# A change to a kernel

A Trainium2 kernel in Tile. Each change is traced through the code before it is run; then its result is given, and at the end why.

## The inputs

From the reference program:

~~~python
D_MODEL = 1024
BATCH = 1
SEQ = 256
DEPTH = 2
CHUNK = 64
HEAD_DIM = 64
EPS = 1e-6
ATTN_HEADS = 8
ATTN_WIDTH = ATTN_HEADS * HEAD_DIM
LEFT_CHUNKS = 8
BAND_CHUNKS = LEFT_CHUNKS + 1
BAND_LEN = BAND_CHUNKS * CHUNK
MAX_REL = 128
REL_TABLE = MAX_REL + CHUNK
SSM_WIDTH = D_MODEL // 4
SSM_GROUP = 16
SSM_GROUPS = SSM_WIDTH // SSM_GROUP
SSM_STATE = 64
DT_MIN = 1e-3
DT_MAX = 1e-1
RET_HEADS = 4
RET_WIDTH = RET_HEADS * HEAD_DIM
ROPE_BASE = 10000.0
MIX_WIDTH = ATTN_WIDTH + SSM_WIDTH + RET_WIDTH
IN_WIDTH = 3 * ATTN_WIDTH + SSM_WIDTH + 4 * RET_WIDTH
N_GROUPS = 4
EXPERTS_PER_GROUP = 8
N_EXPERTS = N_GROUPS * EXPERTS_PER_GROUP
TOP_K = 2
EXPERT_FF = 256
kernel_name = "hybrid_streaming_encoder_hmoe"
~~~

The reference program's inputs, by name, type and shape:

~~~text
x: float32 [1, 256, 1024]
c: float32 [1, 1024]
norm1_g: float32 [2, 1024]
norm2_g: float32 [2, 1024]
w_ada: float32 [2, 1024, 6144]
b_ada: float32 [2, 6144]
w_in: float32 [2, 1024, 2816]
attn_rel_bias: float32 [2, 8, 192]
ssm_a_re: float32 [2, 16, 64]
ssm_a_im: float32 [2, 16, 64]
ssm_log_dt: float32 [2, 16]
ssm_b_re: float32 [2, 16, 64, 16]
ssm_b_im: float32 [2, 16, 64, 16]
ssm_c_re: float32 [2, 16, 16, 64]
ssm_c_im: float32 [2, 16, 16, 64]
ssm_d: float32 [2, 256]
ssm_w_glu: float32 [2, 256, 256]
ssm_b_glu: float32 [2, 256]
ret_gn_g: float32 [2, 256]
w_out: float32 [2, 1024, 1024]
moe_w_group: float32 [2, 1024, 4]
moe_b_group: float32 [2, 4]
moe_w_expert: float32 [2, 1024, 32]
moe_b_expert: float32 [2, 32]
moe_w_gate: float32 [2, 32, 1024, 256]
moe_w_up: float32 [2, 32, 1024, 256]
moe_w_down: float32 [2, 32, 256, 1024]
final_g: float32 [1024]
~~~

## The kernel

This version passes the check below. Parts that the changes do not touch are left out, as marked.

~~~python
import collections
import contextlib
import numpy as np
import concourse.bacc as bacc
import concourse.bass as bass
import concourse.tile as tile
from concourse import mybir
from concourse.bass_utils import run_bass_kernel_spmd
F32 = mybir.dt.float32
F32R = mybir.dt.float32r
BF16 = mybir.dt.bfloat16
I32 = mybir.dt.int32
AF = mybir.ActivationFunctionType
ALU = mybir.AluOpType
AX = mybir.AxisListType
L = 2
S = 256
D = 1024
NE = 32
# ... lines 20 to 31 stand in the diff
        out[n] = (o, o + w)
        o += w
    return out, o
PAR, NPAR = _cols([("bglu", 2), ("dskip", 2), ("gng", 2), ("bre", 256), ("bim", 256), ("cre", 256), ("cim", 256),
                   ("wglu", 512)])
PRB, NPRB = _cols([("rb", 40), ("wr", 320)])
CST, NCST = _cols([("c", 8), ("g1n", 16), ("g2n", 16), ("bada", 96), ("are", 16), ("aim", 16), ("ldt", 16),
                   ("ident", 128), ("tri", 128), ("iota", 64), ("d8", 8), ("cos", 64), ("sin", 64),
                   ("decay", 16), ("fg", 8)])
def body(tc, I, O):
    nc = tc.nc
    V, G, A, PE, SP = nc.vector, nc.gpsimd, nc.scalar, nc.tensor, nc.sync
    with tc.tile_pool(name="cp", bufs=1) as cp, tc.tile_pool(name="ring", bufs=NW) as ring, \
            tc.tile_pool(name="pp", bufs=2, space=bass.MemoryType.PSUM) as pp:
        cnt = [0]
        def nm(s):
            cnt[0] += 1
# ... lines 49 to 55 stand in the diff
        @contextlib.contextmanager
        def phase(name):
            with tc.tile_pool(name=nm(name), bufs=1, reuse_waits="tile") as a, \
                    tc.tile_pool(name=nm(name), bufs=1, reuse_waits="tile") as b:
                now[:] = name, a, b
                yield
        def sb(shape, tag, dt=F32):
            name, a, b = now
            return (a if tag in FIRST[name] else b).tile(shape, dt, name=nm(tag), tag=tag, bufs=BUFS[name].get(tag, 1))
        def tagged(tag):
            return lambda shape, dt=F32: sb(shape, tag, dt)
        b4, b2, y2, b1_ = (tagged(t) for t in ("b4", "b2", "y2", "b1"))
        def big(dt=F32):
            return sb([128, 2048], "big", dt)
# ... lines 70 to 73 left out
        def wload(src, t=None):
            if t is None:
                t = ring.tile([128, 2048], F32, name=nm("w"), tag="w")
            SP.dma_start(t, src)
# ... lines 78 to 81 left out
        def load_win(l, i):
            return ahead.pop((l, i), None) or wload(I["win"][l, i])
# ... lines 84 to 89 left out
        def wslot():
            i = turn[0] % (NW + NW2 + NW3)
            turn[0] += 1
            if i < NW2:
                return sb([128, 2048], "ring2")
            if i < NW2 + NW:
                return ring.tile([128, 2048], F32, name=nm("w"), tag="w")
            return sb([128, 2048], "ring3")
        def load_gu(l, e, h):
            t = wslot()
            src = I["wgu"][l, e, h] if isinstance(e, int) else I["wgu"][l, bass.ds(e, 1), h].rearrange("o p n -> (o p) n")
            SP.dma_start(t, src)
            return t.rearrange("p (k n) -> p k n", k=4)
        def load_wd(l, e):
            t = wslot().rearrange("p (f n) -> p f n", f=2)
            src = I["moe_w_down"][l, e] if isinstance(e, int) else \
                I["moe_w_down"][l, bass.ds(e, 1)].rearrange("o r n -> (o r) n")
            SP.dma_start(t, src.rearrange("(f p) n -> p f n", p=128))
            return t.rearrange("p f (h n) -> p f h n", h=2)
        def part_gu(l, e, k):
            t = y2([128, 512])
# ... lines 111 to 113 left out
        def part_wd(l, e, f, h):
            t = y2([128, 512])
# ... lines 116 to 130 left out
        def C(n):
            return cst[:, CST[n][0]:CST[n][1]]
# ... lines 133 to 139 left out
        ident = C("ident")
# ... lines 141 to 145 left out
        V.tensor_copy(tri_bf, C("tri"))
        th = cp.tile([128, 8], F32, name="cth")
        A.activation(th, C("c"), AF.Tanh, scale=0.5)
        c1 = cp.tile([128, 8], F32, name="cc1")
        V.scalar_tensor_tensor(c1, th, 1.0, C("c"), op0=ALU.add, op1=ALU.mult)
        V.tensor_scalar(c1, c1, 0.5, None, op0=ALU.mult)
        modT = [cp.tile([128, 48], F32, name=f"modT{l}") for l in range(L)]
        def ada_mm(acc, k, w):
            for t in range(4):
                PE.matmul(acc[32 * t:32 * t + 32, :], c1[:, k:k + 1].to_broadcast([128, 32]), w[:, t * 512:(t + 1) * 512],
# ... lines 156 to 162 left out
        def ada_slot(l, j):
# ... lines 164 to 169 left out
            w = ahead.pop((l, "ada", j), None) or load_ada(l, g, k)
# ... lines 171 to 173 left out
        def ada_row(acc):
            row = y2([128, 512])
# ... lines 176 to 178 left out
        def ada_gate(l, g, acc):
            row = y2([128, 512])
            V.tensor_tensor(row, acc, bias_row.pop((l, g)), op=ALU.add)
            gr = gates[l, g] = b4([128, 1024]) if g == 1 else cp.tile([128, 1024], F32, name=nm("gr2"), tag="gr2")
            for h in range(2):
                o = 32 * (2 * g - 2 + h)
                A.dma_start(gr[:, h * 512:(h + 1) * 512], row[o:o + 32, :].unsqueeze(1).to_broadcast([32, 4, 512]))
            return row
        def ada_biased(l, g, row):
            tp = ps("tr")
# ... lines 189 to 193 left out
            tp = ps("tr")
# ... lines 195 to 201 left out
        def along(v, dst, h):
            p = ps("tr")
            for f in range(4):
                col = v[:, h * 4 + f:h * 4 + f + 1]
                PE.matmul(p[:, f * 128:(f + 1) * 128], col.to_broadcast([128, 128]), ident, start=True, stop=True)
            A.activation(dst[:, h * 512:(h + 1) * 512], p, AF.Copy)
# ... lines 208 to 217 left out
        def mean_square(ss):
            v = sb([128, 2], "ssv")
            V.tensor_tensor(v, ss[:, :, 0], ss[:, :, 1], op=ALU.add)
            V.tensor_scalar(v, v, 1.0 / D, EPS, op0=ALU.mult, op1=ALU.add)
# ... lines 222 to 228 left out
        def rms(dst, eng):
            r = rms_scale(dst[:, 0, 0:512])
            V.tensor_scalar(dst[:, 0], x[:, 0], r[:, 0:1], None, op0=ALU.mult)
            if eng is A:
                A.activation(dst[:, 1], x[:, 1], AF.Copy, scale=r[:, 1:2])
            else:
                V.tensor_scalar(dst[:, 1], x[:, 1], r[:, 1:2], None, op0=ALU.mult)
        def round_(dst, src, scale):
            MAGIC = 12582912.0
            V.tensor_scalar(dst, src, scale, MAGIC, op0=ALU.mult, op1=ALU.add)
            V.tensor_scalar(dst, dst, -MAGIC, None, op0=ALU.add)
        LN2H, LN2L = 0.693359375, -2.12194440e-4
        COEF = [1.0 / 5040, 1.0 / 720, 1.0 / 120, 1.0 / 24, 1.0 / 6, 0.5, 1.0]
        def expm1(src, w, tag):
            xx = sb([128, w], tag + "x")
            V.tensor_scalar(xx, src, -87.3, 88.0, op0=ALU.max, op1=ALU.min)
# ... lines 245 to 272 left out
        def mod2pi(dst, src, n):
            round_(n, src, 1.0 / TWO_PI)
            V.scalar_tensor_tensor(dst, n, -C1, src, op0=ALU.mult, op1=ALU.add)
            V.scalar_tensor_tensor(dst, n, -C2, dst, op0=ALU.mult, op1=ALU.add)
            V.scalar_tensor_tensor(dst, n, -C3, dst, op0=ALU.mult, op1=ALU.add)
            V.tensor_scalar(dst, dst, PI, -PI, op0=ALU.min, op1=ALU.max)
        def sincos(sn, cs, ang, half, neg=False):
            A.activation(sn, ang, AF.Sin, scale=(-1.0 if neg else 1.0))
            A.activation(half, ang, AF.Sin, scale=0.5)
            V.tensor_tensor(half, half, half, op=ALU.mult)
            V.tensor_scalar(cs, half, -2.0, 1.0, op0=ALU.mult, op1=ALU.add)
# ... lines 284 to 290 left out
        def s5_prep():
            ldt = C("ldt")
            _, dt = expm1(ldt, 16, "e1")
            live = sb([128, 16], "live")
            V.tensor_scalar(live, ldt, -87.3, None, op0=ALU.is_ge)
            V.tensor_tensor(dt, dt, live, op=ALU.mult)
            zr = sb([128, 16], "zr")
            V.tensor_tensor(zr, C("are"), dt, op=ALU.mult)
            phi = sb([128, 16], "phi")
            V.tensor_tensor(phi, C("aim"), dt, op=ALU.mult)
# ... lines 301 to 316 left out
            V.tensor_tensor(m2, C("are"), C("are"), op=ALU.mult)
            V.tensor_tensor(t, C("aim"), C("aim"), op=ALU.mult)
# ... lines 319 to 321 left out
            V.tensor_tensor(t, nr, C("are"), op=ALU.mult)
            V.tensor_tensor(t2, ni, C("aim"), op=ALU.mult)
            V.tensor_tensor(t, t, t2, op=ALU.add)
            V.tensor_tensor(co_re, t, m2, op=ALU.mult)
            V.tensor_tensor(t, ni, C("are"), op=ALU.mult)
            V.tensor_tensor(t2, nr, C("aim"), op=ALU.mult)
# ... lines 328 to 333 left out
            V.tensor_scalar(t16, C("iota")[:, 0:16], -1.0, None, op0=ALU.add)
            t16 = t16[:, None, :].to_broadcast([128, 16, 16])
            for src, tc_, ts_ in ((ph, fine_c, fine_s), (ph16, crs_c, crs_s)):
                ang = b1_([128, 16, 16])
                red = b1_([128, 16, 16])
                nn = b1_([128, 16, 16])
                V.tensor_tensor(ang, src.unsqueeze(2).to_broadcast([128, 16, 16]), t16, op=ALU.mult)
                mod2pi(red, ang, nn)
                sincos(ts_, tc_, red, nn, neg=True)
        def s5_layer_prep(l):
# ... lines 344 to 346 left out
            cr = co_re[:, l * 8:(l + 1) * 8].unsqueeze(2).to_broadcast([128, 8, 32])
            ci = co_im[:, l * 8:(l + 1) * 8].unsqueeze(2).to_broadcast([128, 8, 32])
            for q in range(2):
                b1 = b1_([128, 8, 32])
                b2 = b1_([128, 8, 32])
                V.tensor_tensor(b1, bre, (cr, ci)[q], op=ALU.mult)
                V.tensor_tensor(b2, bim, (ci, cr)[q], op=ALU.mult)
                V.tensor_tensor(b1, b1, b2, op=(ALU.subtract, ALU.add)[q])
                z = sb([128, 2, 128], "bT")
                p = ps("tr")
                b1f = b1.rearrange("p t c -> p (t c)")
# ... lines 358 to 360 left out
                bt.append(z)
            ncim = b1_([128, 256])
# ... lines 363 to 365 left out
            hg = sb([128, 2], "hgn")
            V.tensor_scalar(hg, Pm(l, "gng"), 0.5, None, op0=ALU.mult)
            return bt, ncim, hb, hg
        def s5(l, prep, uT, yT):
            E_, z_, end = {}, {}, {}
            def tables(st):
                q = l * 8 + st
                E = E_[st] = b2([128, 2, 256])
                t1 = b1_([128, 16, 16])
                t2 = b1_([128, 16, 16])
                fc = fine_c[:, q, None, :].to_broadcast([128, 16, 16])
                fs = fine_s[:, q, None, :].to_broadcast([128, 16, 16])
                gc = crs_c[:, q, :].unsqueeze(2).to_broadcast([128, 16, 16])
                gs = crs_s[:, q, :].unsqueeze(2).to_broadcast([128, 16, 16])
# ... lines 380 to 387 left out
            def inner(st0):
                bus = [ps("sc").rearrange("p (h s) -> p h s", h=2) for _ in range(2)]
# ... lines 390 to 396 left out
            def scan(st, bu):
                q = l * 8 + st
                E = E_.pop(st)
                m1 = b2([128, 2, 256])
                m2 = b2([128, 2, 256])
                V.tensor_tensor(m1, bu, E[:, 0, None, :].to_broadcast([128, 2, 256]), op=ALU.mult)
                V.tensor_tensor(m2, bu, E[:, 1, None, :].to_broadcast([128, 2, 256]), op=ALU.mult)
# ... lines 404 to 406 left out
                r = radius[:, q:q + 1].to_broadcast([128, 256])
                for c in range(2):
                    V.tensor_tensor_scan(w[:, c], r, m1[:, c], 0.0, ALU.mult, ALU.add)
                z1 = b2([128, 2, 256])
                z2 = m1
                V.tensor_tensor(z1, w, E[:, 0, None, :].to_broadcast([128, 2, 256]), op=ALU.mult)
                V.tensor_tensor(z2, w, E[:, 1, None, :].to_broadcast([128, 2, 256]), op=ALU.mult)
# ... lines 414 to 427 left out
            def finish():
                v = b2([128, 2, 256])
# ... lines 430 to 432 left out
                t = b2([128, 2, 256])
# ... lines 434 to 455 left out
        def attention(l, qT, kT, v, bias, yT):
            s_, p_ = {}, {}
            def scores(hp):
                scs = [ps("sc") for _ in range(2)]
                for a, b, q0, k1 in ((0, 256, 128, 256), (256, 384, 0, 128)):
                    for j, sc in enumerate(scs):
                        o = slice(64 * j, 64 * j + 64)
# ... lines 463 to 466 left out
            def softmax(h, sc):
                s = s_[h] = y2([128, 512])
# ... lines 469 to 479 left out
            def turn(h):
                s = s_.pop(h)
                tp = ps("tr")
# ... lines 483 to 485 left out
                pT = p_[h] = y2([128, 512])
                A.activation(pT[:, 0:384], tp[:, 0:384], AF.Copy)
            def mix(hp):
                op = ps("ac")
                pT = [p_.pop(2 * hp + j) for j in range(2)]
                for t in range(2):
                    for j in range(2):
                        o, hc = 64 * j, slice((2 * hp + j) * 64, (2 * hp + j) * 64 + 64)
                        q, k = ((slice(0, 256), slice(0, 256)), (slice(128, 256), slice(256, 384)))[t]
# ... lines 495 to 499 left out
        def retention(prep, qkr, vgr, yT):
            cos = C("cos").rearrange("p (t f) -> p t f", t=2)
            sin = C("sin").rearrange("p (t f) -> p t f", t=2)
            T_ = {}
            def start():
                T_["q"], T_["k"] = (y2([128, 2, 256]) for _ in range(2))
                T_["s"] = [y2([128, 512])[:, 0:384] for _ in range(4)]
            def rope(t):
                a = T_["a", t] = y2([128, 16, 32])
                b = y2([128, 8, 2, 32])
                qv = qkr[:, t].rearrange("p (h f) -> p h f", f=32)
                qv2 = qkr[:, t].rearrange("p (h j f) -> p h j f", j=2, f=32)
                sb8 = sin[:, t, None, :].to_broadcast([128, 8, 32])
                V.tensor_tensor(a, qv, cos[:, t, None, :].to_broadcast([128, 16, 32]), op=ALU.mult)
# ... lines 514 to 518 left out
            def turn(t):
                af = T_.pop(("a", t)).rearrange("p h f -> p (h f)")
                tp = ps("tr")
                for c in range(4):
                    PE.transpose(tp[:, c * 128:(c + 1) * 128], af[:, c * 128:(c + 1) * 128], ident)
                tk = slice(t * 128, (t + 1) * 128)
                for i, n in enumerate("qk"):
                    A.activation(T_[n][:, :, tk], tp[:, i * 256:(i + 1) * 256].rearrange("p (c s) -> p c s", c=2), AF.Copy)
            def scores(c):
                scs = [ps("sc") for _ in range(2)]
                kTr, qTr = T_["k"], T_["q"]
                for a, b, k0, q0 in ((0, 256, 0, 0), (256, 384, 128, 128)):
                    for j, sc in enumerate(scs):
                        o = slice(64 * j, 64 * j + 64)
                        PE.matmul(sc[:, a:b], kTr[o, c, k0:k0 + 128], qTr[o, c, q0:256], start=True, stop=True,
                                  tile_position=(64 * j, 0))
                for j, sc in enumerate(scs):
                    s = T_["s"][2 * c + j]
                    d = [C("decay")[:, t * 8 + 4 + 2 * c + j:][:, 0:1] for t in range(2)]
                    for t in range(2):
                        q = slice(256 * t, 256 * t + 128)
                        V.scalar_tensor_tensor(s[:, q], sc[:, q], d[t], C("tri"), op0=ALU.mult, op1=ALU.mult)
                    A.activation(s[:, 128:256], sc[:, 128:256], AF.Copy, scale=d[0])
            def mix(t):
                sT = T_["s"]
                yp = ps("tr")
                for h in range(4):
                    ye, vc = yp[:, h * 64:(h + 1) * 64], slice(h * 64, (h + 1) * 64)
                    PE.matmul(ye, sT[h][:, t * 128:(t + 1) * 128], vgr[:, 0, vc], start=True, stop=(t == 0))
                    if t:
                        PE.matmul(ye, sT[h][:, 256:384], vgr[:, 1, vc], start=False, stop=True)
                y = b1_([128, 4, 64])
                V.tensor_tensor(y, yp[:, 0:256].rearrange("p (h e) -> p h e", h=4),
                                C("decay")[:, t * 8:t * 8 + 4].unsqueeze(2).to_broadcast([128, 4, 64]), op=ALU.mult)
                mu = sb([128, 4], "rmu")
                V.tensor_reduce(mu, y, axis=AX.X, op=ALU.add)
                V.tensor_scalar(mu, mu, 1.0 / 64, None, op0=ALU.mult)
                V.tensor_tensor(y, y, mu.unsqueeze(2).to_broadcast([128, 4, 64]), op=ALU.subtract)
                sq = b1_([128, 4, 64])
                V.tensor_tensor(sq, y, y, op=ALU.mult)
                var = sb([128, 4], "rvar")
                V.tensor_reduce(var, sq, axis=AX.X, op=ALU.add)
                V.tensor_scalar(var, var, 1.0 / 64, EPS, op0=ALU.mult, op1=ALU.add)
                r = rsqrt(var, 4, "rv")
                V.tensor_tensor(y, y, r.unsqueeze(2).to_broadcast([128, 4, 64]), op=ALU.mult)
                tg = T_["g", t] = b1_([128, 256])
# ... lines 565 to 568 left out
            def out(t):
                tg = T_.pop(("g", t))
                tp = ps("tr")
                for c in range(2):
                    PE.transpose(tp[:, c * 128:(c + 1) * 128], tg[:, c * 128:(c + 1) * 128], ident)
                tk = slice(t * 128, (t + 1) * 128)
# ... lines 575 to 590 left out
        def product(a, get_w, ks, turned, evac, step, banks=None, last=True):
            pt = banks or [ps("mm") for _ in range(2)]
            n = len(ks)
            whs = {}
            def half(i, t):
                k = ks[i]
                first, end = banks is None and i == 0, last and i == n - 1
                if turned:
                    for f in range(2):
                        fs = slice((2 * t + f) * 128, (2 * t + f + 1) * 128)
# ... lines 601 to 603 left out
                else:
                    ts_ = slice(t * 128, (t + 1) * 128)
# ... lines 606 to 610 left out
            for i in range(n):
                whs[i] = split_w(get_w(ks[i]))
                half(i, 0)
                if not last or i < n - 3:
                    half(i, 1)
                elif i == n - 1:
                    done(0)
                    for j in range(n - 3, n):
                        half(j, 1)
# ... lines 620 to 622 left out
        def mixing(l, pre, xn, r4):
            todo = collections.defaultdict(list)
            def at(g, f, *args):
                todo[g].append((f, args))
            def run(g):
                for f, args in todo.pop(g, ()):
                    f(*args)
            with tc.manual_schedule(engines={mybir.EngineType.PE}):
# ... lines 631 to 637 left out
                yT = [big(F32R).rearrange("p (c s) -> p c s", c=8) for _ in range(2)]
# ... lines 639 to 645 left out
                h2 = [early(F32R).rearrange("p (c s) -> p c s", c=8) for _ in range(2)]
                sh, a = mod(l, 0), sb([128, 8], "acol")
                V.scalar_tensor_tensor(a, mod(l, 1), 1.0, Pm(l, "g1n"), op0=ALU.add, op1=ALU.mult)
                for c in range(0, 8, 2):
                    p = ps("tr").rearrange("p (c s) -> p c s", c=2)
# ... lines 651 to 653 left out
                    h = y2([128, 2, 256])
# ... lines 655 to 663 left out
                for k2 in range(4):
                    for k in (0, 1):
                        for f in range(2):
                            fs = slice(k * 256 + f * 128, k * 256 + (f + 1) * 128)
# ... lines 668 to 706 left out
                qT = b4([128, 4, 256])
                kT = b4([128, 4, 256])
                v = b4([128, 2, 512])
                att = {}
                def attend():
                    bias = [sb([128, 1024], "r4").rearrange("p (h k) -> p h k", h=4) for _ in range(2)]
# ... lines 713 to 721 left out
                def to_token(dst):
                    return lambda t, p: A.activation(dst[:, t], p, AF.Copy)
# ... lines 724 to 739 left out
                def out_chunk(k):
                    bank[:] = product(yT, out_w(0), [k], False, None, lambda i: None, banks=list(bank) or None, last=False)
                fill = [(out_chunk, (k,)) for k in (6, 7, 4, 5)]
                def next_fill():
                    if fill:
                        f, args = fill.pop(0)
# ... lines 746 to 755 left out
                def to_x(h):
                    hs = slice(h * 512, (h + 1) * 512)
                    def evac(t, p):
                        tmp = y2([128, 512])
                        V.tensor_tensor(tmp, p, gr1[:, hs], op=ALU.mult)
                        V.tensor_tensor(x[:, t, hs], x[:, t, hs], tmp, op=ALU.add)
# ... lines 762 to 765 left out
                squares.append(ss)
                scr = y2([128, 512])
# ... lines 768 to 772 left out
        def route_prep(l):
# ... lines 774 to 777 left out
            p = ps("tr")
            for k in range(8):
                PE.matmul(p[0:40, 0:1], wr[:, k, :], sh2[:, k:k + 1], start=(k == 0), stop=(k == 7))
            lc = cp.tile([40, 1], F32, name=nm("lc"), tag="lc")
            A.activation(lc, p[0:40, 0:1], AF.Copy)
            V.tensor_tensor(wr, wr, a2.unsqueeze(2).to_broadcast([128, 8, 40]), op=ALU.mult)
            rbs[l] = lc
        def route_bias(l):
            p = ps("tr")
            PE.matmul(p[:, 0:40], rbs[l].to_broadcast([40, 128]), ident[0:40, 0:40], start=True, stop=True)
            V.tensor_tensor(Pm(l, "rb"), Pm(l, "rb"), p[:, 0:40], op=ALU.add)
        def route(l, filler, scaled):
            wr = Pm(l, "wr").rearrange("p (k n) -> p k n", k=8)
# ... lines 791 to 797 stand in the diff
                return p
            def logits(h, t):
                for c in range(4):
                    PE.matmul(pl[:, t * 40:(t + 1) * 40], xT[h, t][:, c * 128:(c + 1) * 128], wr[:, 4 * h + c, :],
                              start=(h + c + t == 0), stop=(h == 1 and c == 3), skip_group_check=True)
            ss = squares.pop()
            scr = y2([128, 512])
            row_squares(ss, 1, 0, scr)
            for h, t in ((0, 0), (0, 1), (1, 0)):
                p = turned(h, t)
                A.activation(xT[h, t], p, AF.Copy)
            logits(0, 0)
            p = turned(1, 1)
            logits(0, 1)
            filler(1)
            scr = y2([128, 512])
# ... lines 814 to 816 left out
            V.tensor_copy(xT[1, 1], p)
# ... lines 818 to 826 left out
            def flat(a):
                return a.rearrange("p n e -> p (n e)")
            def wide(a):
                return a.unsqueeze(2).to_broadcast([128, 10, 8])
            def first_max(src, tag):
                m = sb([128, 10], tag + "m")
                V.tensor_reduce(m, src, axis=AX.X, op=ALU.max)
                at_ = sb([128, 10, 8], tag + "a")
                V.tensor_tensor(at_, src, wide(m), op=ALU.is_equal)
                V.tensor_tensor(at_, at_, C("d8")[:, None, :].to_broadcast([128, 10, 8]), op=ALU.mult)
                f = sb([128, 10], tag + "f")
                V.tensor_reduce(f, at_, axis=AX.X, op=ALU.max)
# ... lines 839 to 845 stand in the diff
            m2, at2, f2 = first_max(ev2, "b")
            def experts_of(a, w):
                return a.rearrange("p (t g) e -> p t g e", t=2)[:, :, 0:4, 0:w]
            o4 = oh1.rearrange("p (t g) e -> p t g e", t=2)[:, :, 4, 0:4].unsqueeze(3).to_broadcast([128, 2, 4, 8])
            at3 = sb([128, 10, 8], "at3")
            V.scalar_tensor_tensor(flat(at3), flat(oh1), 8.0, flat(at2), op0=ALU.mult, op1=ALU.max)
            V.tensor_tensor(experts_of(at3, 8), experts_of(at3, 8), o4, op=ALU.mult)
            mb = sb([128, 2, 32], "mb", dt=BF16)
            V.tensor_tensor(mb.rearrange("p t (g e) -> p t g e", g=4), experts_of(at3, 8),
                            experts_of(f2.unsqueeze(2), 1).to_broadcast([128, 2, 4, 8]), op=ALU.is_ge)
            pq = ps("tr")
            PE.matmul(pq[:, 0:32], tri_bf, mb[:, 0], start=True, stop=True)
            PE.matmul(pq[:, 32:64], ones_bf, mb[:, 0], start=True, stop=False)
            PE.matmul(pq[:, 32:64], tri_bf, mb[:, 1], start=False, stop=True)
            posm = sb([128, 2, 32], "posm")
            V.tensor_tensor(posm, pq[:, 0:64].rearrange("p (t e) -> p t e", t=2), mb, op=ALU.mult)
            cmi = sb([128, 1], "cmi", dt=I32)
# ... lines 863 to 868 stand in the diff
                V.tensor_tensor(ge, lg[:, :, 32:36], m5[:, :, 4:5].to_broadcast([128, 2, 4]), op=ALU.subtract)
                e = sb([128, 2, 5], "ee")
                V.tensor_tensor(e.rearrange("p t g -> p (t g)"), m2, m1, op=ALU.subtract)
                A.activation(ge, ge, AF.Exp)
                A.activation(e, e, AF.Exp)
                gs = sb([128, 2], "gs")
                V.tensor_reduce(gs, ge, axis=AX.X, op=ALU.add)
                w1 = sb([128, 2, 5], "w1")
                V.tensor_scalar(w1, e, 1.0, None, op0=ALU.add)
                V.tensor_tensor(w1, w1, gs.unsqueeze(2).to_broadcast([128, 2, 5]), op=ALU.mult)
# ... lines 879 to 885 stand in the diff
                V.tensor_tensor(flat(both), flat(both), flat(wa), op=ALU.add)
                V.tensor_tensor(comb.rearrange("p t (g e) -> p t g e", g=4), experts_of(both, 8), o4, op=ALU.mult)
            def order():
                pc = ps("ac")
                PE.matmul(pc[:, 0:32], ones_bf, mb[:, 0], start=True, stop=False)
                PE.matmul(pc[:, 0:32], ones_bf, mb[:, 1], start=False, stop=True)
                cnt = sb([128, 32], "cnt")
                V.tensor_copy(cnt, pc[:, 0:32])
# ... lines 894 to 909 stand in the diff
                V.tensor_copy(numi, num)
                posd, comd = sb([128, 2, DYN], "posd"), sb([128, 2, DYN], "comd")
                for t in range(2):
                    sorted_(posd[:, t], posm[:, t, FIX:NE])
                for t in range(2):
                    sorted_(comd[:, t], comb[:, t, FIX:NE])
                V.memset(less, 0.0)
                V.tensor_scalar(less[:, FIX:NE], rank, HEAVY + 0.5, float(CAP - LIGHT), op0=ALU.is_gt, op1=ALU.mult)
                V.tensor_tensor(cnt, cnt, less, op=ALU.add)
                cm = sb([128, 1], "cm")
                V.tensor_reduce(cm, cnt, axis=AX.X, op=ALU.max)
                V.tensor_copy(cmi, cm)
                return numi, posd, comd
            less = sb([128, 32], "less")
            return posm, comb, cmi, r, weights, order, less
        def matrix(D_, at, pos, w):
            n = pos.shape[2]
            for t in range(2):
                V.tensor_tensor(D_[:, t, at:at + n * w].rearrange("p (e s) -> p e s", s=w),
                                C("iota")[:, None, 0:w].to_broadcast([128, n, w]),
                                pos[:, t].unsqueeze(2).to_broadcast([128, n, w]), op=ALU.is_equal)
        def experts(posm, comb, xhi, xlo, a2, sh2, gr2, l, ahead=True, D0=None, between=None, order=None, more=True,
                    late=None):
            hg, Dm = {}, {}
            rounds = []
            if ahead:
                numi, posd, comd = order
                _, num = nc.values_load_multi_w_load_instructions(
                    numi[0:1, :], engines=(mybir.EngineType.SP,), min_val=FIX, max_val=NE - 1,
                    skip_runtime_bounds_check_because="sums of a permutation's 0/1 rows times FIX..NE-1")
                at_ = {"fixed": 0, "heavy": FIX, "light": FIX + HEAVY}
# ... lines 941 to 957 stand in the diff
                gathered(blk, slice(0, rounds[last[blk]][1] + 128), 1)
            def gathered(blk, ss, n):
                pc = {}
                w = ss.stop - ss.start
                for c0 in range(0, 8, n):
                    for i in range(0, 4, 2):
                        for c in range(c0, c0 + n):
                            if i == 0:
                                pc[c] = ps(("tr", "ac")[c // 2 % 2])[:, 0:w]
                            cs = slice(c * 128, (c + 1) * 128)
                            for t in range(2):
                                PE.matmul(pc[c], (xlo if i else xhi)[:, t, cs], Dm[blk][:, t, ss],
# ... lines 970 to 976 stand in the diff
                        else:
                            V.tensor_scalar(h, pc[c], a2[:, c:c + 1], sh2[:, c:c + 1], op0=ALU.mult, op1=ALU.add)
            def slots(r):
                blk, po, w, _, cmb, es = rounds[r]
                Dc = b1_([128, 2, 128])
                for t in range(2):
                    G.tensor_tensor(Dc[:, t].rearrange("p (e s) -> p e s", s=w),
                                    Dm[blk][:, t, po:po + 128].bitcast(F32).rearrange("p (e s) -> p e s", s=w),
                                    cmb[:, t].unsqueeze(2).to_broadcast([128, len(es), w]), op=ALU.mult)
                tp = ps("tr")
                for t in range(2):
# ... lines 988 to 1006 stand in the diff
                    PE.matmul(gu[o:o + w, :], hg[blk, k][:, po + o:po + o + w],
                              ws[k // 4][j][:, k % 4] if ahead else part_gu(l, es[j], k),
                              start=(k == 0), stop=(k == 7), tile_position=(0, o))
                si = b1_([128, 256])
                A.activation(si, gu[:, 0:256], AF.Silu)
                act = b1_([128, 256])
                V.scalar_tensor_tensor(act, gu[:, 256:512], cw, si, op0=ALU.mult, op1=ALU.mult)
                return act
            def turned(act):
                tq = ps("mm")
                for f in range(2):
                    PE.transpose(tq[:, f * 128:(f + 1) * 128], act[:, f * 128:(f + 1) * 128], ident)
                aT = b1_([128, 256])
                A.activation(aT, tq[:, 0:256], AF.Copy)
                return aT
            def down(r, aT):
# ... lines 1023 to 1029 stand in the diff
                    PE.matmul(yp[h][o:o + w, :], aT[:, f * 128 + o:f * 128 + o + w],
                              wd[j][:, f, h] if ahead else part_wd(l, es[j], f, h),
                              start=(f == 0), stop=(f == 1), tile_position=(0, o))
                return yp
            def outputs(yp, end=False):
                out = []
                for h in range(2):
                    y = y2([128, 512]) if end else sb([128, 512], "y")
                    V.tensor_tensor(y, yp[h], gr2[:, h * 512:(h + 1) * 512], op=ALU.mult)
                    if end:
                        out.append((y, None))
                        continue
                    yh = y2([128, 512], F32R)
                    A.activation(yh, y, AF.Copy)
                    yl = y2([128, 512], F32R)
                    V.tensor_tensor(yl, y, yh.bitcast(F32), op=ALU.subtract)
                    out.append((yh, yl))
                return out
            def scatter(sT, ys):
                for h, (yh, yl) in enumerate(ys):
                    hs = slice(h * 512, (h + 1) * 512)
                    for t in range(2):
                        p = ps(("ac", "tr")[h])
                        to = sT[:, t * 128:(t + 1) * 128]
                        if yl is None:
                            PE.matmul(p, to.bitcast(F32), yh, start=True, stop=True)
                        else:
                            PE.matmul(p, to, yh, start=True, stop=False)
                            PE.matmul(p, to, yl, start=False, stop=True)
# ... lines 1059 to 1066 stand in the diff
            sTs, ys, aT = {}, {}, {}
            def downs(r, end=False):
                ys[r] = outputs(down(r, aT.pop(r)), end)
            def scatters(n):
                for r in sorted(ys)[:len(ys) - n]:
                    scatter(sTs.pop(r), ys.pop(r))
            def run(rs):
                with tc.manual_schedule(engines={mybir.EngineType.PE}):
                    for r in rs:
                        blk, po, _, _, _, es = rounds[r]
                        if r == 0:
                            Dm[0] = D0
                            gathered(0, slice(0, 256), 4)
                        elif po == 0:
                            for q in list(aT):
                                downs(q)
                            scatters(1)
# ... lines 1084 to 1091 stand in the diff
                        aT[r] = turned(act)
                        if late and r == len(rounds) - 2:
                            late()
                        if len(es) == 4:
                            downs(r, r == len(rounds) - 1)
                            scatters(1)
# ... lines 1098 to 1106 stand in the diff
            gr2 = gates[l, 2]
            turn[0] = 0
            nxt = [(k, load_ada(l + 1, 0, k, wslot())) for k in range(8)] if more else []
            acc = ps("ac") if more else None
            def filler(n):
                for k, w in nxt[:n]:
                    ada_mm(acc, k, w)
                    if k == 7:
                        ada_finish(l + 1, 0, ada_row(acc))
                del nxt[:n]
            sh2, a2 = mod(l, 3), a2s[l]
            xhi = big(F32R).rearrange("p (t d) -> p t d", t=2)
            xlo = big(F32R).rearrange("p (t d) -> p t d", t=2)
            def scaled(r):
                for t in range(2):
                    for h in range(2):
                        hs = slice(h * 512, (h + 1) * 512)
                        if t and h:
                            G.tensor_scalar(xhi[:, t, hs], x[:, t, hs], r[:, t:t + 1], None, op0=ALU.mult)
                        else:
# ... lines 1127 to 1146 stand in the diff
                        experts(posr, comb, xhi, xlo, a2, sh2, gr2, l, ahead=False)
            fg = []
            def late():
                fg.append(big())
                for h in range(2):
                    along(cst[:, CST["fg"][0]:CST["fg"][1]], fg[0], h)
            experts(posm, comb, xhi, xlo, a2, sh2, gr2, l, D0=D0, between=overflow, order=ordered, more=more,
                    late=None if more else late)
            if not more:
                final(fg[0])
            if more:
                fetch(l + 1)
        def final(fg):
            out = O["out"].rearrange("o (t p) d -> p (o t) d", p=128)
            o = big().rearrange("p (t d) -> p t d", t=2)
            ss = sb([128, 2, 2], "ss")
            scr = y2([128, 512])
# ... lines 1164 to 1169 left out
            for t in range(2):
                for h in (1, 0):
                    hs = slice(h * 512, (h + 1) * 512)
# ... lines 1173 to 1183 left out
        for l in range(L):
            more = l + 1 < L
            with phase("mix"):
                xn = early().rearrange("p (t d) -> p t d", t=2)
                r4 = [sb([128, 2, 512], "r4") for _ in range(2)]
# ... lines 1189 to 1193 left out
            with phase("moe"):
                moe(l, more)
            if more:
                load_prb(l + 1, SP)
def _constants():
# ... lines 1199 to 1206 left out
    decay = np.concatenate([0.125 * np.exp(lg * tok), np.exp(-lg * tok)], axis=2).astype(f)
    out = {
        "ident": np.eye(128, dtype=f), "tri": (p[:, None] <= p[None, :]).astype(f),
        "iota": np.broadcast_to(np.arange(1, CAP + 1, dtype=f), (128, CAP)),
# ... lines 1211 to 1215 left out
def prepare(inp):
# ... lines 1217 to 1236 left out
    for l in range(L):
        wr = np.concatenate([inp["moe_w_expert"][l], inp["moe_w_group"][l], np.zeros((D, 4), f)], axis=1)
# ... lines 1239 to 1242 left out
        for n, src, perm in (("bre", "ssm_b_re", (0, 1, 2)), ("bim", "ssm_b_im", (0, 1, 2)),
                             ("cre", "ssm_c_re", (0, 2, 1)), ("cim", "ssm_c_im", (0, 2, 1))):
            a = inp[src][l].transpose(perm).reshape(8, 2, 64, 16)
# ... lines 1246 to 1268 left out
    bias = np.stack([rb[:, :, off], rb[:, :, dia]], axis=2)
    bias = np.ascontiguousarray(bias.transpose(0, 3, 1, 2, 4)).reshape(L, 128, 2048)
    badar = np.repeat(inp["b_ada"].reshape(L, 3, 4, 1, 512)[:, 1:], 32, axis=3).reshape(L, 2, 128, 512)
# ... lines 1272 to 1276 left out
def kernel(**inputs):
    arrays = prepare(inputs)
    nc = bacc.Bacc("TRN2", target_bir_lowering=False, num_devices=1, dynamic_dma_scratch_size=1024)
    I = {}
    feed = {}
    for n, a in arrays.items():
        a = np.ascontiguousarray(a)
        feed[f"in_{n}_dram"] = a
        I[n] = nc.dram_tensor(f"in_{n}_dram", a.shape, mybir.dt.from_np(a.dtype), kind="ExternalInput").ap()
    O = {"out": nc.dram_tensor("out_0_dram", (1, S, D), F32, kind="ExternalOutput").ap()}
# ... lines 1287 to 1290 left out
~~~

## The check

Each version is built for the chip and then run in the instruction-level simulator with its race detector on. The run must end, and the outputs must be finite and agree with the reference within bounds. A version can fail by a data race, a semaphore race, a deadlock, NaN or inf, wrong values, a read of memory that it has not written, or a refusal by the build. The simulator fills memory that was never written with NaN and refuses most reads of bytes that still belong to an earlier tile. Tile gives a tile its slot at its first write; tiles of one tag take their slots in the order in which the code first writes them, while other ready work may be reordered; a deadlock over slots is found when the kernel is built.

## Change 1, to the kernel above

~~~diff
--- before.py
+++ after.py
@@ -20,12 +20,13 @@
 CAP = 64
 FIX, HEAVY, LIGHT = 6, 6, 32
 DYN = NE - FIX
+HALF = 3
 ORDER = ["fixed"] * 3 + ["light", "heavy"] * 3 + ["light"] * 2
 EPS = 1e-6
 PRIO = 200
 NW = 7
 NW2 = 8
-NW3 = 2
+NW3 = 4
 def _cols(spec):
     out, o = {}, 0
     for n, w in spec:
@@ -49,7 +50,7 @@
             return f"{s}_{cnt[0]}"
         BUFS = {"mix": {"early": 3, "b2": 13, "bT": 2, "r4": 2, "big": 2, "b4": 4, "y2": 8, "b1": 6, "wh": 5,
                         "mx": 4, "smx": 4},
-                "moe": {"ring2": NW2, "ring3": NW3, "big": 2, "b4": 1, "b2": 8, "y2": 4, "b1": 8, "cw": 3},
+                "moe": {"ring2": NW2, "ring3": NW3, "big": 2, "D": 2, "hg": 8, "y2": 4, "b1": 4, "sT": 3, "cw": 3},
                 "prep": {"b1": 4}}
         FIRST = {"mix": {"early", "par", "b2", "bT", "uT", "r4"}, "moe": {"ring2"}, "prep": set()}
         now = []
@@ -791,7 +792,7 @@
             xT = {}
             pl = ps("sc")
             def turned(h, t):
-                xT[h, t] = b2([128, 512])
+                xT[h, t] = y2([128, 512])
                 p = ps("tr")
                 for c in range(4):
                     PE.transpose(p[:, c * 128:(c + 1) * 128], x[:, t, (4 * h + c) * 128:(4 * h + c + 1) * 128], ident)
@@ -839,7 +840,7 @@
                 return m, at_, f
             ev = lg.rearrange("p t (g e) -> p (t g) e", e=8)
             m1, at1, f1 = first_max(ev, "a")
-            oh1, oh2 = sb([128, 10, 8], "oh1"), sb([128, 10, 8], "oh2")
+            oh1 = sb([128, 10, 8], "oh1")
             V.tensor_tensor(oh1, at1, wide(f1), op=ALU.is_equal)
             ev2 = sb([128, 10, 8], "ev2")
             V.scalar_tensor_tensor(flat(ev2), flat(oh1), -1e30, flat(ev), op0=ALU.mult, op1=ALU.add)
@@ -863,6 +864,7 @@
             comb = sb([128, 2, 32], "comb")
             filler(2)
             def weights():
+                oh2 = sb([128, 10, 8], "aa")
                 V.tensor_tensor(oh2, at2, wide(f2), op=ALU.is_equal)
                 m5 = m1.rearrange("p (t g) -> p t g", t=2)
                 ge = sb([128, 2, 4], "ge")
@@ -879,7 +881,7 @@
                 V.reciprocal(w1, w1)
                 w2 = sb([128, 2, 5], "w2")
                 V.tensor_tensor(w2, w1, e, op=ALU.mult)
-                wa, both = sb([128, 10, 8], "wa"), sb([128, 10, 8], "both")
+                wa, both = sb([128, 10, 8], "ev2"), sb([128, 10, 8], "at3")
                 for o, oh, w in ((wa, oh1, w1), (both, oh2, w2)):
                     V.tensor_tensor(o, oh, w.rearrange("p t g -> p (t g)").unsqueeze(2).to_broadcast([128, 10, 8]),
                                     op=ALU.mult)
@@ -894,16 +896,24 @@
                 own = C("iota")[:, FIX - 1:NE - 1]
                 key = sb([128, DYN], "key")
                 V.scalar_tensor_tensor(key, cnt[:, FIX:NE], 64.0, own, op0=ALU.mult, op1=ALU.subtract)
-                sq = [128, DYN, DYN]
-                tmp, oh = sb(sq, "sqa"), sb(sq, "sqb")
+                H = DYN // 2
+                sq = [128, H, DYN]
+                def square():
+                    return y2([128, 512])[:, 0:H * DYN].rearrange("p (a b) -> p a b", a=H)
+                halves = [slice(0, H), slice(H, DYN)]
+                tmp, ohs = square(), [square() for _ in halves]
                 rank = sb([128, DYN], "rank")
-                V.tensor_tensor(tmp, key[:, None, :].to_broadcast(sq), key.unsqueeze(2).to_broadcast(sq), op=ALU.is_ge)
-                V.tensor_reduce(rank, tmp, axis=AX.X, op=ALU.add)
-                V.tensor_tensor(oh, C("iota")[:, 0:DYN].unsqueeze(2).to_broadcast(sq),
-                                rank[:, None, :].to_broadcast(sq), op=ALU.is_equal)
+                for hv in halves:
+                    V.tensor_tensor(tmp, key[:, None, :].to_broadcast(sq), key[:, hv].unsqueeze(2).to_broadcast(sq),
+                                    op=ALU.is_ge)
+                    V.tensor_reduce(rank[:, hv], tmp, axis=AX.X, op=ALU.add)
+                for hv, oh in zip(halves, ohs):
+                    V.tensor_tensor(oh, C("iota")[:, hv].unsqueeze(2).to_broadcast(sq),
+                                    rank[:, None, :].to_broadcast(sq), op=ALU.is_equal)
                 def sorted_(dst, src):
-                    V.tensor_tensor(tmp, oh, src[:, None, :].to_broadcast(sq), op=ALU.mult)
-                    V.tensor_reduce(dst, tmp, axis=AX.X, op=ALU.add)
+                    for hv, oh in zip(halves, ohs):
+                        V.tensor_tensor(tmp, oh, src[:, None, :].to_broadcast(sq), op=ALU.mult)
+                        V.tensor_reduce(dst[:, hv], tmp, axis=AX.X, op=ALU.add)
                 num = sb([128, DYN], "num")
                 sorted_(num, own)
                 numi = sb([128, DYN], "numi", dt=I32)
@@ -941,17 +951,17 @@
                 for r, kind in enumerate(ORDER):
                     i, n, w = at_[kind], *((4, LIGHT) if kind == "light" else (2, CAP))
                     at_[kind] += n
-                    blk, po = (0, r) if i < FIX else (1 + (r - FIX // 2) // 4, (r - FIX // 2) % 4)
+                    blk, po = r // 2, r % 2
                     j = slice(i - FIX, i - FIX + n) if i >= FIX else slice(i, i + n)
                     pos, cmb = (posd[:, :, j], comd[:, :, j]) if i >= FIX else (posm[:, :, j], comb[:, :, j])
                     rounds.append((blk, po * 128, w, pos, cmb, [num[e - FIX] if i >= FIX else e for e in range(i, i + n)]))
             else:
                 for r in range(16):
                     j = slice(2 * r, 2 * r + 2)
-                    rounds.append((r // 4, r % 4 * 128, CAP, posm[:, :, j], comb[:, :, j], [2 * r, 2 * r + 1]))
+                    rounds.append((r // 2, r % 2 * 128, CAP, posm[:, :, j], comb[:, :, j], [2 * r, 2 * r + 1]))
             last = {r[0]: i for i, r in enumerate(rounds)}
             def gather(blk):
-                Dm[blk] = b4([128, 2, 512], F32R)
+                Dm[blk] = sb([128, 2, 256], "D", F32R)
                 for b, po, w, pos, _, _ in rounds:
                     if b == blk:
                         matrix(Dm[blk], po, pos, w)
@@ -970,7 +980,7 @@
                                           start=(i + t == 0), stop=(i + t == 3))
                     for c in range(c0, c0 + n):
                         if (blk, c) not in hg:
-                            hg[blk, c] = b2([128, 512])
+                            hg[blk, c] = sb([128, 256], "hg")
                         h = hg[blk, c][:, ss]
                         if c % 2 or n > 1 and c in (0, 2):
                             A.activation(h, pc[c], AF.Identity, bias=sh2[:, c:c + 1], scale=a2[:, c:c + 1])
@@ -988,19 +998,14 @@
                     PE.transpose(tp[:, t * 128:(t + 1) * 128], Dc[:, t], ident)
                 cw = sb([128, 1], "cw")
                 V.tensor_reduce(cw, tp[:, 0:256], axis=AX.X, op=ALU.add)
-                sT = b1_([128, 256], F32R)
+                sT = sb([128, 256], "sT", F32R)
                 V.tensor_scalar(sT, tp[:, 0:256], 0.0, None, op0=ALU.is_gt)
                 return cw, sT
-            loaded = {}
-            def loads(r):
-                es = rounds[r][5]
-                loaded["gu", r] = [[load_gu(l, e, h) for e in es] for h in range(2)]
-                loaded["wd", r] = [load_wd(l, e) for e in es]
             def gate_up(r, cw):
                 blk, po, w, _, _, es = rounds[r]
                 gu = ps("mm")
                 if ahead:
-                    ws = loaded.pop(("gu", r), None) or [[load_gu(l, e, h) for e in es] for h in range(2)]
+                    ws = [[load_gu(l, e, h) for e in es] for h in range(2)]
                 for k, j in [(k, j) for k in range(8) for j in range(len(es))] if ahead else \
                         [(k, j) for j in range(len(es)) for k in range(8)]:
                     o = w * j
@@ -1023,7 +1028,7 @@
                 _, _, w, _, _, es = rounds[r]
                 yp = [ps("sc") for _ in range(2)]
                 if ahead:
-                    wd = loaded.pop(("wd", r), None) or [load_wd(l, e) for e in es]
+                    wd = [load_wd(l, e) for e in es]
                 for h, f, j in [(h, f, j) for h in range(2) for f in range(2) for j in range(len(es))] if ahead else \
                         [(h, f, j) for j in range(len(es)) for h in range(2) for f in range(2)]:
                     o = w * j
@@ -1059,8 +1064,8 @@
                         V.tensor_tensor(x[:, t, hs], x[:, t, hs], p, op=ALU.add)
             if not ahead:
                 for r in range(16):
-                    if r % 4 == 0:
-                        gather(r // 4)
+                    if r % 2 == 0:
+                        gather(r // 2)
                     cw, sT = slots(r)
                     scatter(sT, outputs(down(r, turned(gate_up(r, cw)))))
                 return
@@ -1084,8 +1089,6 @@
                             gather(blk)
                         cw, sTs[r] = slots(r)
                         act = gate_up(r, cw)
-                        if r == 0:
-                            gathered(0, slice(256, rounds[last[0]][1] + 128), 1)
                         scatters(0)
                         for q in list(aT):
                             downs(q)
@@ -1098,9 +1101,8 @@
                     for q in list(aT):
                         downs(q)
                     scatters(0)
-            half = last[1] + 1
+            half = last[HALF] + 1
             run(range(half))
-            loads(half)
             between()
             run(range(half, len(rounds)))
         def moe(l, more):
@@ -1127,20 +1129,19 @@
                             A.activation(xhi[:, t, hs], x[:, t, hs], AF.Copy, scale=r[:, t:t + 1])
             with tc.manual_schedule(engines={mybir.EngineType.PE, mybir.EngineType.DVE}):
                 posm, comb, cmi, r, weights, order, less = route(l, filler, scaled)
-                D0 = b4([128, 2, 512], F32R)
+                D0 = sb([128, 2, 256], "D", F32R)
                 matrix(D0, 0, posm[:, :, 0:4], CAP)
                 for h in range(2):
                     hs = slice(h * 512, (h + 1) * 512)
                     for t in range(2):
                         V.scalar_tensor_tensor(xlo[:, t, hs], x[:, t, hs], r[:, t:t + 1], xhi[:, t, hs].bitcast(F32),
                                                op0=ALU.mult, op1=ALU.subtract)
-                matrix(D0, 4 * CAP, posm[:, :, 4:FIX], CAP)
             weights()
             ordered = order()
             def overflow():
                 n = nc.values_load(cmi[0:1, 0:1], min_val=0, max_val=S)
                 with tc.If(n > CAP):
-                    posr = sb([128, 2, 32], "posr")
+                    posr = sb([128, 10, 8], "oh1").rearrange("p n e -> p (n e)")[:, 0:64].rearrange("p (t e) -> p t e", t=2)
                     V.tensor_tensor(posr, posm, less.unsqueeze(1).to_broadcast([128, 2, 32]), op=ALU.add)
                     with tc.For_i(0, S // CAP, 1):
                         V.tensor_scalar(posr, posr, -float(CAP), None, op0=ALU.add)
~~~

### Trace

1. The hunks in order.
 - Constants: `HALF = 3` is new, and `NW3` goes from 2 to 4.
 - `BUFS["moe"]`: `b4` and `b2` go, `D` 2, `hg` 8 and `sT` 3 come, `b1` falls from 8 to 4. `big` stays 2 and `y2` stays 4.
 - `route`: `xT` moves from `b2` to `y2`.
 - `oh2`, `wa` and `both` move to tags `aa`, `ev2` and `at3`.
 - `order`: the 26x26 squares become halves of 13x26 in `y2`.
 - Block numbering becomes `r // 2, r % 2`, in both branches.
 - `gather` uses tag `D`, the gathered tiles use `hg`, and `sT` has its own tag.
 - `loads` and its prefetch go.
 - The overflow loop gathers every 2 rounds, and the second gather at `r == 0` goes.
 - `half = last[HALF] + 1`.
 - `D0` is [128, 2, 256] with one `matrix` call; `posr` reuses `oh1`.

2. Space. Growth: `ring3` 2 x 8192 = 16384, `D` 4096, `hg` 8 x 1024 = 8192, `sT` 3072, in all 31744 bytes. Removed: `b4` 4096, `b2` 8 x 2048 = 16384, `b1` 4096, `sqa` and `sqb` 2 x 2720 = 5440 (2704 padded to a multiple of 32), `oh2`, `wa` and `both` 960, `posr` 256, in all 31232. The net is +512 bytes per partition. The full total cannot be formed because some allocations are left out, so nothing here points to a refusal.

3. `xT` in `y2` with 4 slots. First writes run `scr`, `xT[0,0]`, `xT[0,1]`, `xT[1,0]`, which fills four slots. The second `scr` needs one of the four released, for example the first `scr`, whose release follows `row_squares(ss, 1, 0, scr)`. `xT[1,1]` then needs another one released, for example the second `scr`, or `xT[0,0]`, which `logits(0, 0)` has read earlier in PE order. No cycle appears in the printed lines.

4. Reused tags in `weights`. Is `at1` still needed when `oh2` takes `aa`? Its last reader is `V.tensor_tensor(oh1, at1, wide(f1), ...)`, which is earlier. `ev2` is last read in `first_max(ev2, "b")`. `at3` is last read when `mb` is made. `oh1` is last read in the `wa` loop, before `posr`. All four close.

5. `order` in halves. With H = 13, 13 x 26 = 338 fits in 512. Row a of `tmp` compares every key with `key[:, hv]`, and the reduction fills `rank[:, hv]`, the same sums as before. `C("iota")[:, hv]` gives 1..13, then 14..26. Three `y2` tiles are live in four slots. Values are unchanged.

6. Blocks. `ORDER` has 11 rounds: f f f l h l h l h l l. `r // 2` gives block 0 = {0, 1}, 1 = {2, 3}, 2 = {4, 5}, 3 = {6, 7}, 4 = {8, 9}, 5 = {10}. `last[3]` is 7, so `half` is 8, and round 8 has `po == 0`, a block start. `D0` covers experts 0 to 3, which are rounds 0 and 1. Block 1 takes `posm[:, :, 4:6]` for round 2 and `posd[:, :, 6:10]` for round 3. Block 5 writes and reads columns 0:128 only. The indices are right.

7. `D`, `hg`, `sT` and `b1`. Block 2 needs `D0` back, which `slots(1)` has finished with. The eight `hg` tiles of a block are read by `gate_up` ahead of the next block's gather in PE order. At round 2, `scatters(1)` scatters round 0 before `slots(2)`, so at most two `sT` are live. In `b1`, `aT(r-1)`, `Dc`, `si` and `act` make four; `Dc` is freed by its transposes, before `aT(r)` is written. These close.

8. Ring. The modulus is 19, and a light round uses 8 + 4 = 12 tiles, so without `loads` each round's own loads fit. Closed.

9. Who else uses `big`, now that gathers come later? `xhi` and `xlo` are its two slots. The third tile is `fg.append(big())` in `late`, called by `if late and r == len(rounds) - 2`, so at r = 9 in the last layer. Its first write is `A.activation(dst[:, h * 512:(h + 1) * 512], p, AF.Copy)` in `along`. That write needs `xhi` or `xlo` released.
 Before the change, the last block held rounds 7 to 10 and was gathered at round 7, so both were finished by round 9. Now block 5 is gathered at round 10: `elif po == 0:` leads to `gather(blk)`, whose `gathered` reads `(xlo if i else xhi)[:, t, cs]`. Both slots therefore stay held past `late`.

10. Does that only delay the copy, or close a cycle? `along` is called for h = 0 and 1, and each call takes `p = ps("tr")`. The PSUM pool has `bufs=2`, and the visible tags `tr`, `sc`, `ac` and `mm` at two tiles each fill the eight banks that the Trainium skill's PSUM page gives. The helper `ps` itself is left out.
 Both `tr` tiles are filled by `along`, and neither can be evacuated, since the destination `fg[0]` has no slot. Next in code at r = 9 come `downs(9)` and `scatters(1)`. The latter scatters round 8, and for h = 1 it asks for `ps("tr")`, a third tile.
 PE is under `tc.manual_schedule`, so `gathered(5)` cannot pass that scatter. It needs `tr` itself as well: `("tr", "ac")[c // 2 % 2]` is `tr` for c = 0.

11. The cycle: the copy into `fg[0]` waits for `xhi` to be released. That release waits for the gather of block 5. The gather waits, through `tr` and PE order, for the two `along` tiles to be evacuated. Evacuation is the copy itself. Could ACT reordering break it? No, the missing slot can come only from readers behind PE's blocked position. Data does not matter either, since Python unrolls the rounds.

12. Overflow. `gather(r // 2)` at even r gives 16 blocks of two rounds with `po` 0 and 128, and `hg` is 256 wide. `posr` is 64 columns of an 80-column tile. Nothing wrong is found, and layer 0 passes `late=None`.

13. Weighing: the one fault is the slot cycle of steps 9 to 11. It is certain on every schedule, and it should be found when the last layer's slots are assigned during the build, before any value is computed. The space growth of 512 bytes is a minor doubt. The forecast is a deadlock over slots of `big` and `tr`.

Verdict before the run: it deadlocks (chance of passing: 4 in 100).

### Result

The version deadlocked.

~~~text
DeadlockException: Deadlock detected!
Tile big_3290_11571 (needed by I-11577, InstActivation from kernel.py::208) is waiting for a slot of tag 'big' of pool 'moe_2021' (bufs=2); all of that tag's slots are held by big_2022_7630, big_2023_7631.
Tile tr_3307_11630 (needed by I-11631, InstMatmult from kernel.py::1062) is waiting for a slot of tag 'tr' of pool 'pp' (bufs=2); all of that tag's slots are held by tr_3291_11572, tr_3292_11578.
Tile y2_3303_11618 (needed by I-11619, InstActivation from kernel.py::1048) is waiting for a slot of tag 'y2' of pool 'moe_2021' (bufs=4); all of that tag's slots are held by y2_3286_11562, y2_3287_11564, y2_3300_11612, y2_3301_11614.
If the tiles on a line above must be live at the same time, raise bufs= for their tag or give some of them another tag.
  line 1288, in kernel: with tile.TileContext(nc) as tc:
~~~

## Trying a fix

Steps 9 to 11 found it: `big_3290_11571` is `fg[0]`, `tr_3291_11572` and `tr_3292_11578` are the two `along` banks, and `tr_3307_11630` is round 8's scatter for h = 1, which also delays `y2`. `late` must follow block 5's gather at round 10.

~~~diff
--- before.py
+++ after.py
@@ -1094,5 +1094,5 @@
                             downs(q)
                         aT[r] = turned(act)
-                        if late and r == len(rounds) - 2:
+                        if late and r == len(rounds) - 1:
                             late()
                         if len(es) == 4:
~~~

At round 10 `gather(5)` precedes `late` in PE order, so the last reads of `xhi` and `xlo` no longer wait behind the `along` banks. `fg[0]` and then `o` in `final` take the two `big` slots. Round 9 is scattered before `late`, which frees `y2`. No tile is added, so space is unchanged. The deadlock fell after the overflow block, so earlier slots closed; a hidden race or wrong value remains the smaller risk. Chance of passing: 87 in 100.

The patched version passed the check.

The run confirms that moving `late` to `len(rounds) - 1` is enough for the check; the patched version was not run on a chip. It cures the fault: the slot wait now points back to reads earlier in PE order, and all of change 1 otherwise stays. What moves is the place of `along` in PE order: from behind round 9's `turned` to behind round 10's. No other printed place takes a third `big` tile before the last gather.

## Why change 1 failed

The deciding rule, from the check and the message: a tile gets its slot at its first write, and where all of its tag's slots are held, only once a holder is released. With PE order fixed by `manual_schedule`, the wait closes a cycle when PE cannot reach the work that the release depends on until the waiting write is done. Here the two `tr` banks, which only that write can empty, stop PE; with a bank left for PE to go on, the write would only wait.

On a chip. The build stops while the instructions are being ordered, so no program exists and nothing reaches a chip.

The trace in hindsight. The forecast was right, decided by steps 9 to 11. The `y2` line of the message was not foreseen; it follows from the same cycle.

False: step 4, "`oh1` is last read in the `wa` loop". `o4` is a view of `oh1`, and the `comb` product reads it later, still before `posr`. False: step 12, "gives 16 blocks of two rounds". `range(16)` with `r // 2` gives 8 blocks.

Step 10 rested in part on the left-out `ps`; the message confirms that tag `tr` of pool `pp` has two slots. The patched version keeps the same tile sizes and buffer counts and passed, which settles the 512-byte doubt of step 2.

To carry over. When a change regroups rounds so that the last gather comes later, check every tile that takes a slot of the gathered sources' tag: where no slot is free and PE cannot reach the last gather until that first write is done, a slot cycle closes. A first write placed after the last gather avoids it.
